# A change to a kernel

A Trainium2 kernel in raw Bass. Each change is traced through the code before it is run; then its result is given, and at the end why.

## The inputs

From the reference program:

~~~python
D_MODEL = 2048
BATCH = 1
SEQ = 512
DEPTH = 1
HEAD_DIM = 64
N_MIX_HEADS = D_MODEL // HEAD_DIM
MIX_WIDTH = N_MIX_HEADS * HEAD_DIM
A_HEADS = N_MIX_HEADS // 4
A_KV_HEADS = 2
A_WINDOW = 128
A_BLOCK = 128
B_HEADS = N_MIX_HEADS // 4
MOBA_BLOCK = 256
MOBA_TOPK = 3
MOBA_Q_CHUNK = 32
C_HEADS = N_MIX_HEADS - A_HEADS - B_HEADS
C_PATTERNS = ((128, 1), (512, 4), (2048, 16))
MEM_LEN = 256
X_HEADS = 4
X_HEAD_DIM = 128
X_WIDTH = X_HEADS * X_HEAD_DIM
D_FF = -(-8 * D_MODEL // (3 * 256)) * 256
EPS = 1e-5
SPLIT_WIDTHS = (A_HEADS * HEAD_DIM, A_KV_HEADS * HEAD_DIM, A_KV_HEADS * HEAD_DIM,
                B_HEADS * HEAD_DIM, B_HEADS * HEAD_DIM, B_HEADS * HEAD_DIM,
                C_HEADS * HEAD_DIM, C_HEADS * HEAD_DIM, C_HEADS * HEAD_DIM)
IN_WIDTH = sum(SPLIT_WIDTHS)
kernel_name = 'hybrid_swa_moba_dilated_trunk'
_drawn_inputs = setup_inputs
def setup_inputs(seed: int = 0) -> dict:
    key = jax.random.key(seed)
    ks = jax.random.split(key, 20)
    f32 = jnp.float32
    def w(k, fan_in, fan_out):
        return jax.random.normal(k, (DEPTH, fan_in, fan_out), f32) * fan_in ** -0.5
    def gain(k, n):
        return 1.0 + 0.02 * jax.random.normal(k, (DEPTH, n), f32)
    return {
        'x': jax.random.normal(ks[0], (BATCH, SEQ, D_MODEL), f32),
        'mem': jax.random.normal(ks[1], (BATCH, MEM_LEN, D_MODEL), f32),
        'norm_mix': gain(ks[2], D_MODEL),
        'w_in': w(ks[3], D_MODEL, IN_WIDTH),
        'sinks': 0.5 * jax.random.normal(ks[4], (DEPTH, A_HEADS), f32),
        'gain_a': gain(ks[5], A_HEADS * HEAD_DIM),
        'gain_b': gain(ks[6], B_HEADS * HEAD_DIM),
        'gain_c': gain(ks[7], C_HEADS * HEAD_DIM),
        'w_out': w(ks[8], MIX_WIDTH, D_MODEL),
        'norm_xattn': gain(ks[9], D_MODEL),
        'norm_mem': gain(ks[10], D_MODEL),
        'wq_x': w(ks[11], D_MODEL, X_WIDTH),
        'wk_x': w(ks[12], D_MODEL, X_WIDTH),
        'wv_x': w(ks[13], D_MODEL, X_WIDTH),
        'wo_x': w(ks[14], X_WIDTH, D_MODEL),
        'norm_ffn': gain(ks[15], D_MODEL),
        'w_gate': w(ks[16], D_MODEL, D_FF),
        'w_up': w(ks[17], D_MODEL, D_FF),
        'w_down': w(ks[18], D_FF, D_MODEL),
        'norm_final': 1.0 + 0.02 * jax.random.normal(ks[19], (D_MODEL,), f32),
    }
def setup_inputs(seed=0):
    import zlib
    import numpy as np
    out = dict(_drawn_inputs(seed))
    spreads = {}
    factors = {'sinks': 4.393,
     'gain_a': 7.423,
     'gain_b': 7.189,
     'gain_c': 5.29,
     'norm_xattn': 8.0,
     'norm_mem': 8.0,
     'norm_ffn': 4.946,
     'norm_final': 2.917}
    for name, (base, spread) in spreads.items():
        noise = np.random.default_rng([zlib.crc32(name.encode()), seed]).standard_normal(out[name].shape)
        drawn = base * np.exp(spread * noise) if base else spread * noise
        out[name] = __import__('jax').numpy.asarray(drawn.astype(out[name].dtype))
    for name, factor in factors.items():
        out[name] = (out[name] * factor).astype(out[name].dtype)
    return out
~~~

## The kernel

This version passes the check below. Parts that the changes do not touch are left out, as marked.

~~~python
from contextlib import ExitStack
import concourse.bass as bass
from concourse import mybir
F32 = mybir.dt.float32
F32R = mybir.dt.float32r
ACT = mybir.ActivationFunctionType
ALU = mybir.AluOpType
AX_X = mybir.AxisListType.X
P = 128
SEQ = 512
D_MODEL = 2048
KT = D_MODEL // P
TB = SEQ // P
HEAD_DIM = 64
MEM_LEN = 256
MB = MEM_LEN // P
X_HEADS = 4
D_FF = 5632
FT = D_FF // P
UT = 8
NJ = 4
# ... lines 22 to 29 left out
MIX_SCALE = HEAD_DIM ** -0.5
X_SCALE = float(P) ** -0.5
Q_V = 0
Q_BC = 6
Q_KA = Q_BC + BC_PAIRS
Q_VA = Q_KA + 1
Q_QA = Q_VA + 1
Q_OUT = Q_QA + 1
Q_MEM = Q_OUT + KT // 2
Q_XQ = Q_MEM + KT // NJ
Q_XO = Q_XQ + X_HEADS // 2
Q_FFN = Q_XO + 2
N_QUADS = Q_FFN + FT + 2 * NCH
G_MIX, G_OUT, G_X, G_MEM, G_FFN, G_FIN = (KT * n for n in range(6))
N_GAINS = 6 * KT
S_X, S_B, S_C, S_A, S_H1, S_MEM, S_H2, S_FIN = range(1, 9)
R_X, R_XCOL, R_B, R_C, R_A, R_H1, R_MEM, R_MEMCOL, R_H2, R_FIN = range(1, 11)
# ... lines 47 to 53 stand in the diff
        self.rows, self.cols, self.banks = rows, cols, banks
        self.widths = [0] * banks
        for _, _, w, c, _ in rows:
            self.widths[c // SEQ] = max(self.widths[c // SEQ], c % SEQ + w)
WINDOWED = Layout(
    rows=[(1, 0, 256, 0, 256), (2, 128, 256, 256, 256), (3, 256, 256, 512, 256), (0, 0, 128, 768, 384)],
    cols={0: (0, 0, 2), 1: (256, 1, 2), 2: (512, 2, 2), 3: (768, 3, 1)}, banks=2)
CAUSAL = Layout(
    rows=[(3, 0, 512, 0, 0), (2, 0, 384, 512, 128), (0, 0, 128, 896, 384), (1, 0, 256, 1024, 256)],
    cols={0: (0, 0, 4), 1: (512, 1, 3), 3: (896, 3, 1), 2: (1024, 2, 2)}, banks=3)
E_COLS = 1280
def build(nc, xT, memT, stream, gains, sinks, bias_table, identity, outT):
    with ExitStack() as ctx:
        def sb(stack, name, shape, dt=F32):
            return stack.enter_context(nc.sbuf_tensor(name, shape, dt))
        def sem(name):
            return ctx.enter_context(nc.semaphore(name))
        w_raw = sb(ctx, "w_raw", [P, NJ, UT * P])
        w_hi = sb(ctx, "w_hi", [P, NJ, UT * P], F32R)
        w_lo = sb(ctx, "w_lo", [P, NJ, UT * P], F32R)
# ... lines 74 to 79 left out
        proj_raw = sb(ctx, "proj_raw", [P, SEQ])
# ... lines 81 to 86 left out
        root_col = small[:, 1:5]
        rstd_col = small[:, 5:9]
# ... lines 89 to 108 left out
        with ExitStack() as later:
            h = sb(later, "h", [P, KT, SEQ])
            with ExitStack() as crossing:
                km_hi = sb(crossing, "km_hi", [P, X_HEADS, MEM_LEN], F32R)
                km_lo = sb(crossing, "km_lo", [P, X_HEADS, MEM_LEN], F32R)
                vm_hi = sb(crossing, "vm_hi", [P, MB, X_HEADS * P], F32R)
                vm_lo = sb(crossing, "vm_lo", [P, MB, X_HEADS * P], F32R)
                with ExitStack() as loading:
                    mem_raw = sb(loading, "mem_raw", [P, KT, MEM_LEN])
                    mem_hi = sb(loading, "mem_hi", [P, 4, MEM_LEN], F32R)
                    mem_lo = sb(loading, "mem_lo", [P, 4, MEM_LEN], F32R)
                    mem_rstd = sb(loading, "mem_rstd", [P, MEM_LEN])
                with ExitStack() as heads:
                    x_probs = sb(heads, "x_probs", [P, TB, MEM_LEN])
                    xpT_hi = sb(heads, "xpT_hi", [P, MB, SEQ], F32R)
                    xpT_lo = sb(heads, "xpT_lo", [P, MB, SEQ], F32R)
                    xq_hi = sb(heads, "xq_hi", [P, SEQ], F32R)
                    xq_lo = sb(heads, "xq_lo", [P, SEQ], F32R)
                    xo_hi = sb(heads, "xo_hi", [P, X_HEADS, SEQ], F32R)
                    xo_lo = sb(heads, "xo_lo", [P, X_HEADS, SEQ], F32R)
# ... lines 129 to 133 left out
        ps = ctx.enter_context(nc.psum_tensor("ps", [P, 8, SEQ], F32))
# ... lines 135 to 169 left out
        xq_raw_done = sem("xq_raw_done")
        xq_hi_done = sem("xq_hi_done")
        xq_lo_done = sem("xq_lo_done")
# ... lines 173 to 190 left out
        km_raw_done = sem("km_raw_done")
        km_hi_done = sem("km_hi_done")
        km_lo_done = sem("km_lo_done")
        vm_hi_done = sem("vm_hi_done")
        vm_lo_done = sem("vm_lo_done")
# ... lines 196 to 257 left out
        def _(pool):
# ... lines 259 to 282 left out
            def add_out_squares(slot, pair):
# ... lines 284 to 286 left out
                nc.gpsimd.tensor_tensor(squares[:, 0, :], one(vo, pair), one(vo, pair), ALU.mult).then_inc(out_squared, 1)
# ... lines 288 to 301 left out
            def scale_outs(done, event, inverse, first, count):
                pool.wait_ge(norm_ready, event)
                for t in range(first, first + count):
                    nc.gpsimd.tensor_tensor(vo[:, t, :], vo[:, t, :], inverse, ALU.mult).then_inc(done, 1)
# ... lines 306 to 318 left out
            add_squares(2 * KT, SLOT_MEM, MEM_LEN)
            clear_sum(SLOT_H2, S_H1, 6)
            add_squares(3 * KT, SLOT_H2, SEQ)
            clear_sum(SLOT_FIN, S_MEM, 7)
            add_squares(4 * KT, SLOT_FIN, SEQ)
            pool.wait_ge(norm_ready, R_FIN)
            for n in range(KT):
                if out_engine[n] == 1:
                    pool.wait_ge(gained, n + 1)
                    nc.gpsimd.tensor_tensor(h[:, n, :], h[:, n, :], rstd[:, :], ALU.mult).then_inc(out_ready[1], 1)
        @block.scalar
        def _(act):
# ... lines 331 to 336 left out
            act.dma_start(proj_raw[:, 0:P], identity).then_inc(tables_landed, 16)
            def split(q, j):
                act.wait_ge(w_landed[j], q * 16 + 16)
                passed(act, w_used[j], q)
                nc.scalar.activation(w_hi[:, j, :], w_raw[:, j, :], ACT.Copy).then_inc(w_hi_done[j], 1)
            def scaled_hi(k, src, column):
                nc.scalar.activation(one(act_hi, k), src, ACT.Copy, scale=gain_col(column, k)).then_inc(act_hi_done, 1)
# ... lines 344 to 350 left out
            def take_root(summed, event, dst, src, n_features, inverted=None):
                act.wait_ge(norm_summed, summed)
                passed(act, norm_ready, event - 1 if inverted is None else inverted)
                nc.scalar.activation(dst, src, ACT.Sqrt, bias=eps, scale=1.0 / n_features).then_inc(norm_root, 1)
            def k_hi(pair):
                for n in range(2):
                    act.wait_ge(proj_raw_done, k_event(pair))
                    nc.scalar.activation(k_twice[rows_of(n), n, :], proj_raw[rows_of(n), :], ACT.Copy)\
                        .then_inc(proj_hi_done[n], 1)
                for n in range(2):
                    last = nc.scalar.activation(k_twice[rows_of(1 - n), n, :], proj_raw[rows_of(n), :], ACT.Copy)
                last.then_inc(k_doubled, 1)
            def q_hi(pair):
                for n in range(2):
                    act.wait_ge(proj_raw_done, q_event(pair))
                    nc.scalar.activation(q_both[rows_of(n), n, :], proj_raw[rows_of(n), :], ACT.Copy)\
# ... lines 367 to 376 left out
            nc.scalar.activation(ident[:, :], proj_raw[:, 0:P], ACT.Copy).then_inc(ident_set, 1)
            for u in range(2 * NJ, NJ * (Q_BC + 1) + 3):
                split(u // NJ, u % NJ)
                if u == 9:
                    take_root(S_X, R_X, root[:, :], ps[:, 4, :], D_MODEL)
                    take_root(S_X, R_XCOL, root_col, ps[:, 5, 0:TB], D_MODEL)
                if u < NJ * Q_BC + NJ and u % 8 == 3:
# ... lines 384 to 386 left out
                    for b in range(TB):
                        slots = vo[:, NJ * group:NJ * (group + 1), b * P:(b + 1) * P]
                        nc.scalar.activation(slots, ps[:, 4 * (group % 2) + b, :].rearrange("p (s n) -> p s n", n=P),
                                             ACT.Copy, scale=rstd_col[:, b:b + 1]).then_inc(v_copied, 1)
# ... lines 391 to 393 left out
            def stage_v(pair):
# ... lines 395 to 400 left out
                for n in range(2):
                    last = nc.scalar.activation(v_both[n][:, :, rows_of(n)], v[:, :, rows_of(n)], ACT.Copy)
                last.then_inc(v_hi_done, 1)
            def stage_va():
# ... lines 405 to 407 left out
                for n in range(2):
                    last = nc.scalar.activation(v_both[n][:, :, rows_of(n)], v[:, :, rows_of(n)], ACT.Copy)
# ... lines 410 to 418 left out
            def normalized_hi(n, pair):
# ... lines 420 to 425 left out
                for i, _, w, c, _ in lay.rows:
                    nc.scalar.activation(probs_hi[:, c:c + w], probs[n][:, c:c + w], ACT.Copy,
                                         scale=row_inv[n][:, i:i + 1]).then_inc(probs_hi_done[n], 1)
            def turned_hi(n, pair, lay=None):
                lay = lay or layout(pair)
                for b in range(lay.banks):
                    act.wait_ge(turned[n][b], pair + 1)
                    w = lay.widths[b]
                    nc.scalar.activation(probsT_hi[:, b * SEQ:b * SEQ + w], ps[:, head_bank(n, b), :w], ACT.Copy)\
                        .then_inc(pT_hi_done[n][b], 1)
            def copy_out(n, pair):
# ... lines 437 to 441 left out
                nc.scalar.activation(dst, ps[rows_of(1 - n), head_bank(n, 2), :], ACT.Copy)\
# ... lines 443 to 469 left out
            def last_cycle(m):
                pair = BC_PAIRS + m
                turned_hi(1, pair - 1)
                for t in {2: range(6), 3: range(C_PAIRS, BC_PAIRS)}.get(m, ()):
                    if t % 8 == 0:
                        act.wait_ge(w_used[2 + t // 8], Q_QA + 1)
                    out_hi(t)
                copy_out(1, pair - 1)
                exponentials(0, pair, True)
                normalized_hi(0, pair)
                if m < 2:
                    split(Q_VA + m, 3)
                if m == 2:
                    for t in range(6, C_PAIRS):
                        out_hi(t)
                exponentials(1, pair, True)
                if m == 0:
                    take_root(S_B, R_B, root[:, :], ps[:, 4, :], B_PAIRS * P)
                    take_root(S_C, R_C, squares[:, 1, :], ps[:, 7, :], C_PAIRS * P, R_B - 1)
                early, late = ((Q_QA, 0), (Q_OUT, 0), (Q_OUT, 2), (Q_OUT + 1, 0))[m], \
                    ((Q_QA, 1), (Q_OUT, 1), (Q_OUT, 3), (Q_OUT + 1, 1))[m]
                if m != 2:
                    split(*early)
                turned_hi(0, pair)
                if m == 2:
                    split(*early)
                if m == 0:
                    stage_va()
                normalized_hi(1, pair)
                if m == 0:
                    split(*late)
                    split(Q_QA, 2)
                    copy_out(0, pair)
                    q_hi(pair + 1)
                else:
                    if m < 3:
                        q_hi(pair + 1)
                    copy_out(0, pair)
                    if m < 3:
                        split(*late)
            cycle(0)
            with act.Fori(1, BC_PAIRS) as pair:
                cycle(pair)
            for m in range(A_PAIRS):
                last_cycle(m)
            turned_hi(1, PAIRS - 1)
            split(Q_OUT + 1, 1)
            copy_out(1, PAIRS - 1)
# ... lines 518 to 524 left out
            take_root(S_A, R_A, root[:, :], ps[:, 5, :], A_PAIRS * P)
# ... lines 526 to 550 left out
            def mem_part(k):
                if k >= 4:
                    act.wait_ge(w_used[k % NJ], Q_MEM + k // NJ)
                nc.scalar.activation(mem_hi[:, k % 4, :], mem_raw[:, k, :], ACT.Copy,
                                     scale=gain_col(G_MEM, k)).then_inc(mem_hi_done, 1)
            act.wait_ge(mem_landed, 16)
            for k in range(4):
                mem_part(k)
            out_quad(KT // 2 - 1)
            act.wait_ge(w_used[3], Q_MEM)
            for k in range(KT):
                split(Q_MEM + 1 + k // NJ, k % NJ)
                if k + 4 < KT:
                    mem_part(k + 4)
                scaled_hi(k, h[:, k, :], G_X)
                square(2 * KT + k, mem_raw[:, k, :], MEM_LEN)
                if k == 7:
                    take_root(S_H1, R_H1, root[:, :], ps[:, 0, :], D_MODEL)
            def x_query_hi(n):
                act.wait_ge(xq_raw_done, n + 1)
                nc.scalar.activation(xq_hi[:, :], proj_raw[:, :], ACT.Copy).then_inc(xq_hi_done, 1)
            split(Q_XQ + 1, 0)
            split(Q_XQ + 1, 1)
            x_query_hi(0)
            take_root(S_MEM, R_MEM, root[:, :MEM_LEN], ps[:, 2, MEM_LEN:], D_MODEL)
            take_root(S_MEM, R_MEMCOL, root_col[:, :MB], ps[:, 3, MEM_LEN:MEM_LEN + MB], D_MODEL)
            act.wait_ge(norm_ready, R_MEMCOL)
            for b in range(MB):
                nc.scalar.activation(vm_hi[:, b, :], ps[:, 6 + b, :], ACT.Copy,
                                     scale=rstd_col[:, b:b + 1]).then_inc(vm_hi_done, 1)
            for n in range(X_HEADS):
                act.wait_ge(km_raw_done, n + 1)
                nc.scalar.activation(km_hi[:, n, :], proj_raw[:, (n % 2) * MEM_LEN:(n % 2 + 1) * MEM_LEN], ACT.Copy)\
                    .then_inc(km_hi_done, 1)
            def x_exponentials(n):
                act.wait_ge(x_neg, n + 1)
                for i in range(TB):
                    last = nc.scalar.activation(x_probs[:, i, :], ps[:, 2 + i // 2, (i % 2) * MEM_LEN:(i % 2 + 1) * MEM_LEN],
                                                ACT.Exp, bias=neg_max[0][:, i:i + 1], accum_out=row_sum[0][:, i:i + 1])
                last.then_inc(x_exp, 1)
            def x_turned_hi(n):
                act.wait_ge(x_turned, n + 1)
                for b in range(MB):
                    nc.scalar.activation(xpT_hi[:, b, :], ps[:, 4 + b, :], ACT.Copy).then_inc(xpT_hi_done, 1)
            def x_out_hi(n):
                act.wait_ge(x_mixed, n + 1)
                nc.scalar.activation(xo_hi[:, n, :], ps[:, X_OUT_BANKS[n], :], ACT.Copy).then_inc(xo_hi_done, 1)
            split(Q_XQ + 1, 2)
            split(Q_XQ + 1, 3)
            x_exponentials(0)
            x_query_hi(1)
            for n in range(2):
                split(Q_XO, 2 * n)
# ... lines 604 to 619 stand in the diff
                scaled_hi(n, h[:, n, :], G_FFN)
                square_h(3 * KT + n, n)
                if n % CH == CH - 1:
                    split(Q_FFN, n // CH)
            def gate_up(c, f, q):
                tile = c * CH + f
                split(q + 1, 0)
                split(q + 1, 1)
                act.wait_ge(gate_scaled, tile + 1)
                nc.scalar.activation(gate_val[:, :], gate_val[:, :], ACT.Silu).then_inc(gate_silu, 1)
                split(q + 1, 2)
                split(q + 1, 3)
                own_wait(act, c)
                act.wait_ge(g_raw_done, tile + 1)
                nc.scalar.activation(one(g_hi, (c % 2) * CH + f), up_val[:, :], ACT.Copy).then_inc(g_hi_done, 1)
            for f in range(CH):
                if f == 0:
                    take_root(S_H2, R_H2, root[:, :], ps[:, 0, :], D_MODEL)
# ... lines 638 to 644 left out
            def gain_h(n):
                act.wait_ge(squared, 4 * KT + n + 1)
                nc.scalar.activation(h[:, n, :], h[:, n, :], ACT.Copy, scale=gain_col(G_FIN, n)).then_inc(gained, 1)
# ... lines 648 to 656 left out
            take_root(S_FIN, R_FIN, root[:, :], ps[:, 4, :], D_MODEL)
        @block.vector
        def _(dve):
            def split(q, j):
                dve.wait_ge(w_hi_done[j], q + 1)
                nc.vector.tensor_tensor(w_lo[:, j, :], w_raw[:, j, :], w_hi[:, j, :].bitcast(F32), ALU.subtract)\
                    .then_inc(w_lo_done[j], 1)
            def scaled_lo(event, k, src, column):
                dve.wait_ge(act_hi_done, event)
                nc.vector.scalar_tensor_tensor(act_lo[:, k, :], src, gain[:, column + k:column + k + 1],
                                               act_hi[:, k, :].bitcast(F32), ALU.mult, ALU.subtract)\
                    .then_inc(act_lo_done, 1)
# ... lines 669 to 672 left out
            for u in range(2 * NJ):
                split(u // NJ, u % NJ)
                dve.wait_ge(x_landed[u], 16)
                for k in (2 * u, 2 * u + 1):
                    scaled_lo(k + 1, k, x_raw[:, k, :], G_MIX)
            def stage_v(pair, src=None):
                dve.wait_ge(v_hi_done, pair + 1)
                v = (one(vo, pair) if src is None else src).rearrange("p (b n) -> p b n", n=P)
                for n in range(2):
                    last = nc.vector.tensor_tensor(v_both[n][:, :, rows_of(1 - n)], v[:, :, rows_of(n)],
                                                   v_both[n][:, :, rows_of(n)].bitcast(F32), ALU.subtract)
# ... lines 684 to 691 left out
            def proj_scaled(event, q, j, bank, scale):
# ... lines 693 to 695 left out
                return nc.vector.scalar_tensor_tensor(proj_raw[:, :], ps[:, bank, :], scale, rstd[:, :], ALU.mult, ALU.mult)
            def key(pair, q, bank=1):
                e = k_event(pair)
                proj_scaled(e, q, 1, bank, 1.0).then_inc(proj_raw_done, 1)
                for n in range(2):
                    dve.wait_ge(proj_hi_done[n], e)
                    nc.vector.tensor_tensor(k_lo[rows_of(n), :], proj_raw[rows_of(n), :],
                                            k_twice[rows_of(n), n, :].bitcast(F32), ALU.subtract)\
                        .then_inc(proj_lo_done[n], 1)
            def query(pair, q, j=3, bank=0):
# ... lines 706 to 708 left out
                for n in range(2):
                    dve.wait_ge(proj_hi_done[n], e)
                    nc.vector.tensor_tensor(q_both[rows_of(1 - n), n, :], proj_raw[rows_of(n), :],
                                            q_both[rows_of(n), n, :].bitcast(F32), ALU.subtract)\
                        .then_inc(proj_lo_done[n], 1)
            for u in range(2 * NJ, NJ * (Q_BC + 1) + 3):
                split(u // NJ, u % NJ)
                if u == 9:
                    invert(R_X, rstd[:, :], root[:, :])
                    invert(R_XCOL, rstd_col, root_col)
# ... lines 719 to 722 left out
            def maxima(n, pair, with_sink):
# ... lines 724 to 740 left out
                last = nc.vector.tensor_scalar(neg_max[n], row_max[n], -1.0, None, ALU.mult)
# ... lines 742 to 752 left out
            def normalized_lo(n, pair):
                counts = [in_register(dve, pair * TB + (m + 1)) for m in range(TB)]
                for m, (i, _, w, c, _) in enumerate(layout(pair).rows):
                    own_wait(dve, pair)
                    dve.wait_ge(probs_hi_done[n], counts[m])
                    last = nc.vector.scalar_tensor_tensor(probs_lo[:, c:c + w], probs[n][:, c:c + w], row_inv[n][:, i:i + 1],
                                                          probs_hi[:, c:c + w].bitcast(F32), ALU.mult, ALU.subtract)
                last.then_inc(probs_lo_done[n], 1)
            def turned_lo(n, pair, lay=None):
                lay = lay or layout(pair)
                for b in range(lay.banks):
                    dve.wait_ge(pT_hi_done[n][b], pair + 1)
                    w = lay.widths[b]
                    nc.vector.tensor_tensor(probsT_lo[:, b * SEQ:b * SEQ + w], ps[:, head_bank(n, b), :w],
                                            probsT_hi[:, b * SEQ:b * SEQ + w].bitcast(F32), ALU.subtract)\
                        .then_inc(pT_lo_done[n][b], 1)
            def out_lo(t):
                scaled_lo(KT + t + 1, t, vo[:, OUT_ORDER[t], :], G_OUT)
# ... lines 771 to 791 left out
            def last_cycle(m):
# ... lines 793 to 795 left out
                    for t in range(4):
                        out_lo(t)
                maxima(0, pair, True)
                add_out(1, pair - 1)
                maxima(1, pair, True)
                invert_sums(0, pair, True)
                if m == 3:
                    for t in range(C_PAIRS, BC_PAIRS):
                        out_lo(t)
                normalized_lo(0, pair)
                if m < 2:
                    split(Q_VA + m, 3)
                if m == 2:
                    for t in range(4, C_PAIRS):
                        out_lo(t)
                invert_sums(1, pair, True)
                if m == 0:
                    proj_scaled(q_event(pair) + 1, Q_VA, 1, 1, 1.0).then_inc(va_raw_done, 1)
                early, late = ((Q_QA, 0), (Q_OUT, 0), (Q_OUT, 2), (Q_OUT + 1, 0))[m], \
                    ((Q_QA, 1), (Q_OUT, 1), (Q_OUT, 3), (Q_OUT + 1, 1))[m]
                split(*early)
                turned_lo(0, pair)
                if m == 0:
                    stage_v(BC_PAIRS, ps[:, 1, :])
                normalized_lo(1, pair)
                if m == 0:
                    invert(R_B, root[:, :], root[:, :])
                    invert(R_C, squares[:, 1, :], squares[:, 1, :])
                    split(*late)
                    split(Q_QA, 2)
                    add_out(0, pair)
                    query(pair + 1, Q_VA)
                else:
                    if m < 3:
                        query(pair + 1, Q_QA, 2 * m - 1, 2 - m)
                    add_out(0, pair)
                    if m < 3:
                        split(*late)
            cycle(0)
            with dve.Fori(1, BC_PAIRS) as pair:
                cycle(pair)
            for m in range(A_PAIRS):
                last_cycle(m)
            turned_lo(1, PAIRS - 1)
            split(Q_OUT + 1, 1)
# ... lines 841 to 845 left out
            for t in range(BC_PAIRS, PAIRS):
                nc.vector.tensor_tensor(vo[:, t, :], vo[:, t, :], root[:, :], ALU.mult).then_inc(out_scaled_a, 1)
# ... lines 848 to 869 left out
            def mem_part(k):
                dve.wait_ge(mem_hi_done, k + 1)
                nc.vector.scalar_tensor_tensor(mem_lo[:, k % 4, :], mem_raw[:, k, :], gain[:, G_MEM + k:G_MEM + k + 1],
                                               mem_hi[:, k % 4, :].bitcast(F32), ALU.mult, ALU.subtract)\
# ... lines 874 to 877 left out
            for k in range(KT):
# ... lines 879 to 881 left out
                scaled_lo(2 * KT + k + 1, k, h[:, k, :], G_X)
                if k == 7:
                    invert(R_H1, rstd[:, :], root[:, :])
                    dve.wait_ge(norm_ready, R_H1)
            def x_query_raw(n):
                dve.wait_ge(w_used[2 * (n % 2) + 1], Q_XQ + n // 2 + 1)
                passed(dve, xq_lo_done, n)
                if n == 1:
                    dve.wait_ge(km_lo_done, X_HEADS)
                nc.vector.scalar_tensor_tensor(proj_raw[:, :], ps[:, n % 2, :], X_SCALE, rstd[:, :], ALU.mult, ALU.mult)\
                    .then_inc(xq_raw_done, 1)
            def x_query_lo(n):
                dve.wait_ge(xq_hi_done, n + 1)
                nc.vector.tensor_tensor(xq_lo[:, :], proj_raw[:, :], xq_hi[:, :].bitcast(F32), ALU.subtract)\
                    .then_inc(xq_lo_done, 1)
            split(Q_XQ + 1, 0)
            split(Q_XQ + 1, 1)
            x_query_raw(0)
            x_query_lo(0)
            invert(R_MEM, mem_rstd[:, :], root[:, :MEM_LEN])
            invert(R_MEMCOL, rstd_col[:, :MB], root_col[:, :MB])
            dve.wait_ge(norm_ready, R_MEMCOL)
            dve.wait_ge(xq_lo_done, 1)
            for b in range(MB):
                dve.wait_ge(vm_hi_done, b + 1)
                nc.vector.scalar_tensor_tensor(vm_lo[:, b, :], ps[:, 6 + b, :], rstd_col[:, b:b + 1],
                                               vm_hi[:, b, :].bitcast(F32), ALU.mult, ALU.subtract)\
                    .then_inc(vm_lo_done, 1)
            def km_lo_half(n):
                dve.wait_ge(km_hi_done, n + 1)
                nc.vector.tensor_tensor(km_lo[:, n, :], proj_raw[:, (n % 2) * MEM_LEN:(n % 2 + 1) * MEM_LEN],
                                        km_hi[:, n, :].bitcast(F32), ALU.subtract).then_inc(km_lo_done, 1)
            for n in range(X_HEADS):
                passed(dve, km_lo_done, n - 1)
                nc.vector.tensor_tensor(proj_raw[:, (n % 2) * MEM_LEN:(n % 2 + 1) * MEM_LEN], ps[:, 2 + n, :MEM_LEN],
                                        mem_rstd[:, :], ALU.mult).then_inc(km_raw_done, 1)
                if n:
                    km_lo_half(n - 1)
            km_lo_half(X_HEADS - 1)
            def x_maxima(n):
                dve.wait_ge(x_scored, n + 1)
                nc.vector.tensor_reduce(row_max[0], ps[:, 2:4, :].rearrange("p b (i n) -> p (b i) n", n=MEM_LEN),
                                        AX_X, ALU.max).then_inc(max_taken, 1)
                dve.wait_ge(max_taken, PAIRS * 2 * TB + n + 1)
                nc.vector.tensor_scalar(neg_max[0], row_max[0], -1.0, None, ALU.mult).then_inc(x_neg, 1)
            def x_normalize(n):
                dve.wait_ge(x_exp, n + 1)
                nc.vector.reciprocal(row_inv[0], row_sum[0]).then_inc(inv_done[0], 1)
                dve.wait_ge(inv_done[0], PAIRS + n + 1)
                for i in range(TB):
                    last = nc.vector.tensor_scalar(x_probs[:, i, :], x_probs[:, i, :], row_inv[0][:, i:i + 1], None,
                                                   ALU.mult)
                last.then_inc(x_ready, 1)
            def x_turned_lo(n):
                for b in range(MB):
                    dve.wait_ge(xpT_hi_done, MB * n + b + 1)
                    nc.vector.tensor_tensor(xpT_lo[:, b, :], ps[:, 4 + b, :], xpT_hi[:, b, :].bitcast(F32),
                                            ALU.subtract).then_inc(xpT_lo_done, 1)
            def x_out_lo(n):
                dve.wait_ge(xo_hi_done, n + 1)
                nc.vector.tensor_tensor(xo_lo[:, n, :], ps[:, X_OUT_BANKS[n], :], xo_hi[:, n, :].bitcast(F32), ALU.subtract)\
                    .then_inc(xo_lo_done, 1)
            split(Q_XQ + 1, 2)
            split(Q_XQ + 1, 3)
            x_maxima(0)
            x_query_raw(1)
            x_normalize(0)
            x_query_lo(1)
            for n in range(2):
                split(Q_XO, 2 * n)
                x_turned_lo(n)
# ... lines 953 to 961 stand in the diff
                        dve.wait_ge(w_used[n // CH], Q_XO + part + 1)
                    else:
                        dve.wait_ge(xo_summed, (part * KT + n) // CH * (CH - 1) + n % CH + 1)
                    add_to_h(n, XO_BANKS[part][n % len(XO_BANKS[part])])
            x_turned_lo(2)
            x_add(0, range(4))
            x_maxima(3)
# ... lines 969 to 978 stand in the diff
            x_add(0, range(12, 16))
# ... lines 980 to 990 stand in the diff
                split(q + 1, 1)
                dve.wait_ge(w_used[1], q + 1)
                passed(dve, g_lo_done, tile)
                nc.vector.tensor_tensor(gate_val[:, :], ps[:, 4 + f % 2, :], rstd[:, :], ALU.mult)\
                    .then_inc(gate_scaled, 1)
                split(q + 1, 2)
                dve.wait_ge(w_used[3], q + 1)
                nc.vector.tensor_tensor(up_val[:, :], ps[:, 6 + f % 2, :], rstd[:, :], ALU.mult).then_inc(up_scaled, 1)
                dve.wait_ge(up_scaled, tile + 1)
                dve.wait_ge(gate_silu, tile + 1)
                nc.vector.tensor_tensor(up_val[:, :], gate_val[:, :], up_val[:, :], ALU.mult).then_inc(g_raw_done, 1)
                split(q + 1, 3)
                dve.wait_ge(g_hi_done, tile + 1)
                slot = (c % 2) * CH + f
                nc.vector.tensor_tensor(one(g_lo, slot), up_val[:, :], one(g_hi, slot).bitcast(F32), ALU.subtract)\
                    .then_inc(g_lo_done, 1)
# ... lines 1007 to 1026 left out
            for n in range(KT):
                if out_engine[n] == 0:
                    dve.wait_ge(gained, n + 1)
                    nc.vector.tensor_tensor(h[:, n, :], h[:, n, :], rstd[:, :], ALU.mult).then_inc(out_ready[0], 1)
        @block.tensor
        def _(pe):
# ... lines 1033 to 1038 left out
            def feature_unit(q, j, bank, half, act_event=None, tiles=range(UT)):
                if tiles[0] == 0:
                    unit_ready(q, j)
                for t in tiles:
                    k = UT * half + t
                    if act_event is not None:
                        pe.wait_ge(act_lo_done, act_event + k + 1)
                    cols = slice(t * P, (t + 1) * P)
                    last = product(ps[:, bank, :], w_hi[:, j, cols], w_lo[:, j, cols], act_hi[:, k, :], act_lo[:, k, :],
                                   k == 0, k == KT - 1)
                if tiles[-1] == UT - 1:
                    last.then_inc(w_used[j], 1)
# ... lines 1051 to 1081 left out
            for j in range(NJ):
                if j == 2:
                    pe.wait_ge(v_copied, 3 * TB)
                feature_unit(Q_BC, j, (7, 0)[j // 2], j % 2)
# ... lines 1086 to 1134 left out
            def run(halves):
                for q, j, bank, half, tiles, event in halves:
                    feature_unit(q, j, bank, half, event, tiles)
# ... lines 1138 to 1158 left out
            FRONT, BACK = range(UT // 2), range(UT // 2, UT)
            def bc_fill(pair):
                q = fill_quad(pair)
                halves = [(q, j, 1 - j // 2, j % 2, tiles, None) for j in range(NJ) for tiles in (FRONT, BACK)]
                return halves[:1], halves[1:4], halves[4:6], halves[6:]
# ... lines 1164 to 1166 left out
            def turn_va():
                pe.wait_ge(va_raw_done, 1)
                for b in range(TB):
                    last = nc.tensor.transpose(ps[:, 1, b * P:(b + 1) * P], proj_raw[:, b * P:(b + 1) * P],
# ... lines 1171 to 1177 left out
            def halves_of(q, j, bank, half, event=None):
                return [(q, j, bank, half, tiles, event) for tiles in (FRONT, BACK)]
# ... lines 1180 to 1184 left out
            def out_pair(q, j, n, first):
                def half(m):
# ... lines 1187 to 1196 left out
                return [lambda: half(0), lambda: half(1)]
# ... lines 1198 to 1210 left out
            for half in out_pair(Q_OUT + 1, 1, 2, C_PAIRS) + out_pair(Q_OUT + 1, 2, 0, BC_PAIRS) \
                    + out_pair(Q_OUT + 1, 3, 2, BC_PAIRS):
                half()
            with pe.Fori(2, KT // 2) as g:
                for half in range(2):
                    for m in range(2):
                        if half == 0:
                            pe.wait_ge(h_added, g * 2 + (m - 1))
                        feature_unit(g + Q_OUT, 2 * half + m, m, half)
            for k in range(KT):
                j = k % NJ
                if k == NJ:
                    pe.wait_ge(h_added, KT)
                    pe.wait_ge(square_added, 2 * KT)
                    sum_squares(square_sum[:, SLOT_H1, :], 0)
                unit_ready(Q_MEM + k // NJ, j)
                pe.wait_ge(mem_lo_done, k + 1)
                m = k % 4
                for n in range(X_HEADS):
                    cols = slice(n * P, (n + 1) * P)
                    product(ps[:, 2 + n, :MEM_LEN], w_hi[:, j, cols], w_lo[:, j, cols], mem_hi[:, m, :], mem_lo[:, m, :],
                            k == 0, k == KT - 1)
                for b in range(MB):
                    tok = slice(b * P, (b + 1) * P)
# ... lines 1235 to 1245 stand in the diff
                for i in range(TB):
                    tok = slice(i * P, (i + 1) * P)
                    last = product(ps[:, 2 + i // 2, (i % 2) * MEM_LEN:(i % 2 + 1) * MEM_LEN], xq_hi[:, tok],
                                   xq_lo[:, tok], km_hi[:, n, :], km_lo[:, n, :], True, True)
                last.then_inc(x_scored, 1)
            def x_turn(n):
                pe.wait_ge(x_ready, n + 1)
                for b in range(MB):
                    for i in range(TB):
                        last = nc.tensor.transpose(ps[:, 4 + b, i * P:(i + 1) * P], x_probs[:, i, b * P:(b + 1) * P],
                                                   ident[:, :].bitcast(F32))
                last.then_inc(x_turned, 1)
            def x_mix(n):
                pe.wait_ge(xpT_lo_done, MB * (n + 1))
                pe.wait_ge(vm_lo_done, MB)
                if n >= 2:
                    pe.wait_ge(xo_lo_done, (1, 3)[n - 2])
                cols = slice(n * P, (n + 1) * P)
                for b in range(MB):
                    last = product(ps[:, X_OUT_BANKS[n], :], vm_hi[:, b, cols], vm_lo[:, b, cols], xpT_hi[:, b, :],
                                   xpT_lo[:, b, :], b == 0, b == MB - 1)
                last.then_inc(x_mixed, 1)
            pe.wait_ge(norm_root, R_H1)
            x_query(0)
            pe.wait_ge(square_added, 3 * KT)
            sum_squares(square_sum[:, SLOT_MEM, :MEM_LEN], 2, MEM_LEN, MEM_LEN, cols=(3, MEM_LEN, MB))
            x_query(1)
            x_scores(0)
            for n in range(2):
# ... lines 1275 to 1282 stand in the diff
                for n in tiles:
                    if n % CH == 0:
                        unit_ready(Q_XO + part, n // CH)
                    if n >= len(banks):
                        pe.wait_ge(h_added, (1 + part) * KT + n + 1 - len(banks))
                    elif part == 1 and n == 2:
                        pe.wait_ge(h_added, 2 * KT)
                    for k in range(2):
                        cols = slice((n % CH * 2 + k) * P, (n % CH * 2 + k + 1) * P)
                        last = product(ps[:, banks[n % len(banks)], :], w_hi[:, n // CH, cols], w_lo[:, n // CH, cols],
                                       xo_hi[:, 2 * part + k, :], xo_lo[:, 2 * part + k, :], k == 0, k == 1)
                    last.then_inc(w_used[n // CH] if n % CH == CH - 1 else xo_summed, 1)
            x_turn(2)
            x_project(0, range(0, 4))
            x_scores(3)
            x_mix(2)
            x_project(0, range(4, 8))
            x_turn(3)
            x_project(0, range(8, 12))
            x_mix(3)
            x_project(0, range(12, 16))
            x_project(1, range(KT))
            def narrow_quads(q, r_hi, r_lo, slot, added):
                for u in range(2 * NJ):
                    j = u % NJ
                    unit_ready(q + u // NJ, j)
                    pe.wait_ge(h_added, added + max(0, 2 * u - 2))
# ... lines 1310 to 1315 left out
            def gate_up(c, f, q):
                tile = c * CH + f
                event = 3 * KT if isinstance(c, int) and f == 0 else None
                for half in range(2):
                    if half == 0:
                        passed(pe, gate_scaled, tile - 1)
                    feature_unit(q, half, 4 + f % 2, half, event)
# ... lines 1323 to 1325 left out
                for half in range(2):
                    if half == 0:
                        passed(pe, up_scaled, tile - 1)
                    feature_unit(q, 2 + half, 6 + f % 2, half)
# ... lines 1330 to 1358 left out
def weight_stream(np, w_in, w_out, wq, wk, wv, wo, w_gate, w_up, w_down):
    def tiles(w):
# ... lines 1361 to 1363 left out
    def features(w, n):
        return [unit([w[k, n] for k in range(UT * half, UT * half + UT)]) for half in range(2)]
# ... lines 1366 to 1372 left out
    qa = qa.reshape(D_MODEL, 2 * A_PAIRS, HEAD_DIM)[:, heads].reshape(D_MODEL, a_w)
# ... lines 1374 to 1377 left out
    for q, k, n in ((qb, kb, B_PAIRS), (qc, kc, C_PAIRS)):
        q, k = tiles(q), tiles(k)
        for p in range(n):
            units += features(k, p) + features(q, p)
    qa = tiles(qa)
    units += features(tiles(ka), 0) + features(qa, 0) + features(tiles(va), 0)
    for p in range(1, A_PAIRS):
        units += features(qa, p)
    rows_a = w_out[:a_w].reshape(2 * A_PAIRS, HEAD_DIM, D_MODEL)[heads].reshape(a_w, D_MODEL)
    o = tiles(np.concatenate([w_out[a_w + b_w:], w_out[a_w:a_w + b_w], rows_a]))
# ... lines 1388 to 1394 left out
    k3, v3 = wk.reshape(KT, P, X_HEADS * P), wv.reshape(KT, P, X_HEADS * P)
    units += [unit([k3[k], v3[k]]) for k in range(KT)]
    for n in range(X_HEADS):
        units += features(tiles(wq), n)
    def narrow(w, k0):
        return [unit([w[k0 + k, 2 * u + m] for m in range(2) for k in range(CH)]) for u in range(KT // 2)]
    o = tiles(wo)
    units += [unit([o[2 * part + k, 4 * u + m] for m in range(4) for k in range(2)]) for part in range(2) for u in range(4)]
    gate, up, down = tiles(w_gate), tiles(w_up), tiles(w_down)
# ... lines 1404 to 1411 left out
def kernel(x, mem, norm_mix, w_in, sinks, gain_a, gain_b, gain_c, w_out, norm_xattn, norm_mem,
# ... lines 1413 to 1433 left out
    outT = nc.dram_tensor("outT", (D_MODEL, SEQ), F32, kind="ExternalOutput").ap()
    build(nc, *args, outT)
    result = run_bass_kernel_spmd(nc, [arrays], core_ids=[0]).results[0]["outT"]
    return np.ascontiguousarray(result.T).reshape(1, SEQ, D_MODEL)
~~~

## The check

Each version is built for the chip and then run in the instruction-level simulator with its race detector on. The run must end, and the outputs must be finite and agree with the reference within bounds. A version can fail by a data race, a semaphore race, a deadlock, NaN or inf, wrong values, a read of memory that it has not written, or a refusal by the build. The simulator fills memory that was never written with NaN and refuses most reads of bytes that still belong to an earlier tile. The race detector takes semaphore waits and drains, with what follows from them, as order. Queue order serves between TensorE's matmuls and transposes, except in the row-tile case below; on another engine it does not order a compute instruction's write after an earlier compute instruction's read, whatever the distance. It also counts as data races, when nothing orders them, two engines on one PSUM bank and 32-partition quadrant, reads included; two matmuls from different row tiles of one tiling mode into one bank and quadrant; and two Pool instructions in which different Q7 cores both read or both write the same 16 partitions, the cores being counted from each operand's start partition. A wait on an engine's compute instruction covers its earlier compute instructions. Most reads of SBUF or PSUM bytes last written under another tensor's name are refused, padding included.

## Change 1, to the kernel above

~~~diff
--- before.py
+++ after.py
@@ -47,7 +47,7 @@
 SLOT_X, SLOT_B, SLOT_C, SLOT_A, SLOT_H1, SLOT_MEM, SLOT_H2, SLOT_FIN = 0, 1, 0, 1, 0, 1, 0, 1
 OUT_BANKS = (1, 0, 2, 3)
 X_OUT_BANKS = (6, 7, 6, 6)
-XO_BANKS = ((0, 1, 7), (2, 3, 0, 1))
+XO_BANKS = ((0, 1, 7), (2, 3, 0, 1, 6, 7))
 OUT_ORDER = [*range(B_PAIRS, BC_PAIRS), *range(B_PAIRS), *range(BC_PAIRS, PAIRS)]
 class Layout:
     def __init__(self, rows, cols, banks):
@@ -604,16 +604,16 @@
                 x_turned_hi(n)
                 x_exponentials(n + 1)
                 split(Q_XO, 2 * n + 1)
+                x_out_hi(n)
                 x_query_hi(n + 2)
-                x_out_hi(n)
             x_turned_hi(2)
+            split(Q_XO + 1, 0)
             x_exponentials(3)
             x_out_hi(2)
-            split(Q_XO + 1, 0)
             x_turned_hi(3)
             split(Q_XO + 1, 1)
+            split(Q_XO + 1, 2)
             x_out_hi(3)
-            split(Q_XO + 1, 2)
             split(Q_XO + 1, 3)
             for n in range(KT):
                 act.wait_ge(h_added, 2 * KT + n + 1)
@@ -953,9 +953,9 @@
                 x_maxima(n + 1)
                 x_normalize(n + 1)
                 split(Q_XO, 2 * n + 1)
+                x_out_lo(n)
                 x_query_raw(n + 2)
                 x_query_lo(n + 2)
-                x_out_lo(n)
             def x_add(part, tiles):
                 for n in tiles:
                     if n % CH == CH - 1:
@@ -969,10 +969,11 @@
             split(Q_XO + 1, 0)
             x_add(0, range(4, 6))
             x_normalize(3)
+            x_add(0, range(6, 7))
             x_out_lo(2)
-            x_add(0, range(6, 8))
+            x_add(0, range(7, 8))
+            x_turned_lo(3)
             split(Q_XO + 1, 1)
-            x_turned_lo(3)
             x_add(0, range(8, 12))
             split(Q_XO + 1, 2)
             x_out_lo(3)
@@ -980,11 +981,12 @@
             split(Q_XO + 1, 3)
             for n in range(KT):
                 x_add(1, [n])
-                if n:
-                    scaled_lo(3 * KT + n, n - 1, h[:, n - 1, :], G_FFN)
                 if n % CH == CH - 1:
                     split(Q_FFN, n // CH)
-            scaled_lo(4 * KT, KT - 1, h[:, KT - 1, :], G_FFN)
+                if n >= 4:
+                    scaled_lo(3 * KT + n - 3, n - 4, h[:, n - 4, :], G_FFN)
+            for n in range(KT - 4, KT):
+                scaled_lo(3 * KT + n + 1, n, h[:, n, :], G_FFN)
             def gate_up(c, f, q):
                 tile = c * CH + f
                 split(q + 1, 0)
@@ -1235,11 +1237,11 @@
                     last = product(ps[:, 6 + b, :], mem_hi[:, m, tok], mem_lo[:, m, tok], w_hi[:, j, X_HEADS * P:],
                                    w_lo[:, j, X_HEADS * P:], k == 0, k == KT - 1)
                 last.then_inc(w_used[j], 1)
-            def x_query(n, halves=(0, 1)):
+            def x_query(n, halves=(0, 1), tiles=range(UT)):
                 if n >= 2 and halves[0] == 0:
                     pe.wait_ge(xq_raw_done, n - 1)
                 for half in halves:
-                    feature_unit(Q_XQ + n // 2, 2 * (n % 2) + half, n % 2, half, 2 * KT if n == 0 else None)
+                    feature_unit(Q_XQ + n // 2, 2 * (n % 2) + half, n % 2, half, 2 * KT if n == 0 else None, tiles)
             def x_scores(n):
                 pe.wait_ge(xq_lo_done, n + 1)
                 pe.wait_ge(km_lo_done, X_HEADS)
@@ -1275,8 +1277,9 @@
                 x_query(n + 2, (0,))
                 x_turn(n)
                 x_scores(n + 1)
-                x_query(n + 2, (1,))
+                x_query(n + 2, (1,), FRONT)
                 x_mix(n)
+                x_query(n + 2, (1,), BACK)
             def x_project(part, tiles):
                 pe.wait_ge(xo_lo_done, 2 * part + 2)
                 banks = XO_BANKS[part]
~~~

### Trace

1. Inventory, in diff order.
 - `XO_BANKS[1]` grows from (2,3,0,1) to (2,3,0,1,6,7).
 - ACT: `x_out_hi(n)` moves before `x_query_hi(n + 2)`. `split(Q_XO + 1, 0)` moves before `x_exponentials(3)`, and `split(Q_XO + 1, 2)` before `x_out_hi(3)`.
 - DVE loop: `x_out_lo(n)` (`xo_lo_done`, banks 6/7) moves before `x_query_raw(n + 2)` (reads bank n%2, increments `xq_raw_done`) and `x_query_lo`.
 - DVE tail: `x_add(0, …)` is cut into 6..7 and 7..8, and `x_turned_lo(3)` moves before `split(Q_XO + 1, 1)`.
 - DVE part 1: `scaled_lo` lags by four tiles, with the last four in a separate loop.
 - PE: `x_query` takes `tiles`. The second half runs FRONT, then `x_mix(n)`, then BACK.

2. Bank rotation in part 1. Tiles 0..5 use 2,3,0,1,6,7, tile 6 uses 2, tile 10 uses 6, tile 11 uses 7, and tiles 12..15 use 2,3,0,1. The wait for n >= 6 is `h_added >= 32 + n - 5`. At n=6 that is 33, tile 0 of part 1 added, the previous user of bank 2. At n=15 it is 42, tile 9, bank 1. Tile 2 waits for 32, which covers part 0's reads of banks 0, 1 and 7, so tile 5 in bank 7 is safe. Bank 6 at tile 4: its last readers are `x_out_hi(3)` and `x_out_lo(3)`, and `pe.wait_ge(xo_lo_done, 4)` at the head of part 1 covers them. Banks 2 and 3 held the scores of head 3, and `x_turn(3)` waited for `x_ready` 4, past their reads.

3. Do the FFN up products in banks 6/7 collide with part 1's tiles 10 and 11? `gate_up` at f=0 waits for `act_lo_done` up to 3*KT+16 = 64. That last `scaled_lo` stands after every `x_add` on DVE, and a wait covers earlier instructions, so both banks are free.

4. `scaled_lo` events. At n=4 the call is (49, 0), at n=9 (54, 5), at n=15 (60, 11), then (61..64, 12..15). Every k gets event 3*KT+k+1, matching the ACT order `scaled_hi(n, …)`. `split(Q_FFN, n // CH)` on DVE at n=3 waits for ACT's split, which follows `h_added` 36, given by the `x_add` just before. No cycle appears. `square_h` is left out.

5. ACT tail. `split(Q_XO + 1, 0)` needs `w_used[0]` at Q_XO+1, from PE's part 0 tile 3. Tile 3 waits for `h_added` 17, which DVE gives in `x_add(0, range(4))` after `x_turned_lo(2)`, fed by the earlier `x_turned_hi(2)`. `x_exponentials(3)` then waits for `x_neg` 4 from `x_maxima(3)`, which precedes DVE's `split(Q_XO + 1, 0)`. It proceeds.

6. DVE tail. `x_add` of tile 6 needs PE tile 6, whose wait is `h_added` 20 (tile 3). `x_out_lo(2)` needs `xo_hi_done` 3, from ACT after exponentials 3. Tile 7 needs `h_added` 21, already given. `x_turned_lo(3)` needs `x_turn(3)`, which needs `x_ready` 4 from `x_normalize(3)` before it. ACT's `split(Q_XO + 1, 2)` needs tile 11, whose wait is 25 (tile 8), added after `split(…, 1)`. No deadlock there.

7. PE split. `unit_ready` runs when `tiles[0] == 0` and `w_used` increments when `tiles[-1] == 7`. FRONT then BACK gives one of each. k runs 8..11 and 12..15, and stop falls at k=15. `FRONT` is bound earlier in the same body. `x_mix` goes to bank 6 or 7, so the open group in bank n%2 keeps its bits.

8. DVE loop order: what did `xo_lo_done` cover before? In the trip n=1 the old order was `x_query_raw(3)`, `x_query_lo(3)`, `x_out_lo(1)`. Hence `xo_lo_done` 2 implied that `x_query_raw(3)` had finished reading `ps[:, n % 2, :]` = bank 1. The new order is `x_out_lo(1)`, `x_query_raw(3)`, `x_query_lo(3)`, so the implication is gone.

9. Who writes bank 1 next? PE after the loop does `x_turn(2)`, then `x_project(0, range(0, 4))`, with banks (0,1,7). Tile 0 writes bank 0. Its reader `x_query_raw(2)` stands in trip n=0, before `x_out_lo(1)`, so it is covered. Tile 1 writes bank 1.

10. Waits met by PE before tile 1:
 - `pe.wait_ge(x_ready, 3)`: `x_normalize(2)`, earlier than `x_query_raw(3)` on DVE.
 - `pe.wait_ge(xo_lo_done, 2)`: `x_out_lo(1)`, now also earlier.
 - `unit_ready(Q_XO, 0)`: the body is left out, but that unit is split by DVE in trip n=0.
 - `n >= len(banks)` is false for n=1, and the `elif` needs part 1.
 - The only wait that covers the read, `pe.wait_ge(xq_lo_done, n + 1)` = 4 in `x_scores(3)`, comes after tiles 0..3. Tile 3's wait for `h_added` 17 would also cover it, since `x_add` follows on DVE, but it too is past tile 1.

11. Could the read already be over through x_out's chain? `x_out_lo(1)` needs `xo_hi_done` 2, which needs `x_mixed` 2 from `x_mix(1)`, which PE now issues before the BACK half of `x_query(3)`. `x_query_raw(3)` waits for `w_used[3]` from that BACK half. So the DVE read of bank 1 starts only after BACK ends, while PE goes on through eight transposes and tile 0 to tile 1 with no wait on the read. The Trainium skill's PSUM page says that a TensorE write and a VectorE access on one bank and quadrant at once are a collision, with wrong data for the reader. Here nothing orders the write after the read.

12. Is the same hole open in trip n=0? `x_query(3, (0,))` writes bank 1 after `xq_raw_done` 2, which `x_query_raw(1)` gives. `x_query(2)` waits for 1. Those close. On ACT, `x_query_hi(3)` reads `proj_raw` rather than PSUM, so its move opens no bank.

13. Weighing: the bank rotation, the event numbers and the cross-engine order hold. The one fault is part 0's tile 1 matmul into bank 1 against `x_query_raw(3)` on DVE, which lost its cover when `x_out_lo(1)` moved ahead. It is missing in every schedule, and a detector that takes only waits and drains, with what follows from them, as order between two engines should report it before any wrong value is compared. The forecast is a data race.

Verdict before the run: it fails with a data race (chance of passing: 4 in 100).

### Result

The version failed with a data race.

~~~text
PsumBankConflict: PSUM bank conflict (core 0): PE WRITE(ps) and the earlier DVE READ(ps) both use PSUM bank 1, partitions 0-31, and nothing orders them: the earlier instruction is DVE instruction #978 and engine PE is only synchronized with DVE instructions through #977.
Prior Instruction I-2897 : DVE TensorScalarPtr wait:S[xq_lo_done]>=3 out=[dt.float32@proj_raw_set:[[512, 128], [1, 512]]] in=[dt.float32@ps_set+512:[[4096, 128], [1, 512]], 0.08838834764831845, dt.float32@rstd_set:[[512, 128], [1, 512]]] op0=AluOpType.mult reverse0=False op1=AluOpType.mult reverse1=False apply_transpose=False is_tensor_scalar_addr=False is_scalar_tensor_tensor=True is_tensor_tensor_scan=False negate_second_output=False  update:S[xq_raw_done]++1
Current Instruction I-6009 :  PE Matmult out=[dt.float32@ps_set+512:[[4096, 128], [1, 512]]] in=[dt.float32r@xo_hi_set:[[2048, 128], [1, 512]], dt.float32r@w_hi_set+256:[[4096, 128], [1, 128]]] start_tensor_calc=True stop_tensor_calc=False tile_size=(128, 128) tile_position=(0, 0) 
~~~

## Trying a fix

Steps 9 to 11 found this fault. DVE #978 is `x_query_raw(3)`: it waits for `xq_lo_done` 3 and reads bank 1. PE reaches only #977, likely `x_out_lo(1)`. PE I-6009 is part 0 tile 1, with `w_hi` offset 256. A wait for `xq_raw_done` 4 supplies the order and keeps the moved lines.

~~~diff
--- before.py
+++ after.py
@@ -1297,4 +1297,5 @@
                     last.then_inc(w_used[n // CH] if n % CH == CH - 1 else xo_summed, 1)
             x_turn(2)
+            pe.wait_ge(xq_raw_done, X_HEADS)
             x_project(0, range(0, 4))
             x_scores(3)
~~~

The fourth `xq_raw_done` increment comes from the read itself, so tile 1 follows it. `x_query_raw(3)` needs only `w_used[3]` from the BACK half, already issued by PE, and `xq_lo_done` 3 from earlier DVE work; no cycle arises. Four is the final count, so no later increment can race. Banks 6 and 7 and the lagged `scaled_lo` appear covered by other waits. A second fault in left-out lines is the remaining risk; a pass is likely. Chance of passing: 90 in 100.

The patched version passed the check.

The run confirms that waiting for `xq_raw_done` 4 orders the read before tile 1; the patched version was not run on a chip. It cures the fault and keeps every line of the change. Placed before the call, the wait also holds tile 0, whose bank 0 was already covered, so that overlap is given up. The printed code shows no second place to mend, and no hunk was tested alone.

## Why change 1 failed

The rule that decides the case is on the Trainium skill's PSUM page: two engines on one bank and quadrant must be kept in order. The page gives an error and wrong reads when they overlap.

Before the change, `x_query_raw(3)` stood ahead of `x_out_lo(1)` on DVE. The wait `pe.wait_ge(xo_lo_done, 2 * part + 2)` therefore covered the bank 1 read as well.

A late read would take the new product. A chip is thus exposed to harm whenever timing lets the read overlap that write or come after it; the changed version was not run on a chip.

The trace in hindsight. Steps 8 to 11 decided it, and what they say of the moved `x_out_lo(1)`, the value 2 that PE waits for and bank 1 at tile 1 holds.

Recounted: part 1 waits for 33 at n=6 and 42 at n=15; part 0 waits for 17, 20, 21 and 25 at tiles 3, 6, 7 and 11; the `scaled_lo` events are 49, 54, 60 and 61 to 64; `x_turn(2)` has eight transposes.

Step 4 left `square_h` open, and step 10 the body of `unit_ready`. The message settles the latter for this pair, since it shows that no wait met by PE covered the read. Step 10 is wrong to call the wait in `x_scores(3)` the only one that covers the read: as its next sentence says, tile 3's wait for `h_added` 17 covers it too, and PE meets that one first. Both come after tile 1, so the verdict stands.

The patched version keeps the six-bank rotation, the lag of four, the split query and the reordered splits, so its pass bears on steps 2 to 7 taken together; no run tested one of those hunks alone.

To carry over. When an instruction that increments a semaphore moves ahead of a PSUM access on the same engine, list what each wait on that semaphore covered implicitly. Then check the next access by another engine to that bank and quadrant, reads included, for another wait that still covers it.
